# A change to a kernel

A Trainium2 kernel in raw Bass for eight cores. Each change is traced through the code before it is run; then its result is given, and at the end why.

## The inputs

From the reference program:

~~~python
D_MODEL = 1024
BATCH = 16
SEQ = 2048
DEPTH = 2
D_FF = ((8 * D_MODEL // 3 + 255) // 256) * 256
D_CONV = D_MODEL // 2
CONV_WIDTH = 31
D_SHORT = D_MODEL // 4
SHORT_WIDTH = 3
D_POOL = D_MODEL // 4
POOL_WINDOWS = (2, 4, 8, 16)
POOL_GROUPS = len(POOL_WINDOWS)
POOL_GROUP_DIM = D_POOL // POOL_GROUPS
N_BRANCH = 3
IN_COLS = 2 * D_CONV + 3 * D_SHORT + D_POOL + N_BRANCH * D_MODEL
EPS = 1e-6
_SPLITS = list(np.cumsum([D_CONV, D_CONV, D_SHORT, D_SHORT, D_SHORT, D_POOL]).tolist())
def setup_inputs(seed: int = 0) -> dict:
    key = jax.random.key(seed)
    ks = jax.random.split(key, 24)
    def dense(k, shape):
        return jax.random.normal(k, shape, jnp.float32) * (shape[-2] ** -0.5)
    def gain(k, shape, s=0.05):
        return 1.0 + s * jax.random.normal(k, shape, jnp.float32)
    def small(k, shape, s=0.02):
        return s * jax.random.normal(k, shape, jnp.float32)
    return {
        "x": jax.random.normal(ks[0], (BATCH, SEQ, D_MODEL), jnp.float32),
        "norm_ffn1_g": gain(ks[1], (DEPTH, D_MODEL)),
        "ffn1_w_gate": dense(ks[2], (DEPTH, D_MODEL, D_FF)),
        "ffn1_w_up": dense(ks[3], (DEPTH, D_MODEL, D_FF)),
        "ffn1_w_down": dense(ks[4], (DEPTH, D_FF, D_MODEL)),
        "norm_mix_g": gain(ks[5], (DEPTH, D_MODEL)),
        "w_in": dense(ks[6], (DEPTH, D_MODEL, IN_COLS)),
        "conv_dw": jax.random.normal(ks[7], (DEPTH, CONV_WIDTH, D_CONV), jnp.float32) * (CONV_WIDTH ** -0.5),
        "conv_b": small(ks[8], (DEPTH, D_CONV)),
        "conv_ln_g": gain(ks[9], (DEPTH, D_CONV)),
        "conv_ln_b": small(ks[10], (DEPTH, D_CONV)),
        "w_pa": dense(ks[11], (DEPTH, D_CONV, D_MODEL)),
        "short_dw": jax.random.normal(ks[12], (DEPTH, SHORT_WIDTH, D_SHORT), jnp.float32) * (SHORT_WIDTH ** -0.5),
        "w_pb": dense(ks[13], (DEPTH, D_SHORT, D_MODEL)),
        "pool_w": dense(ks[14], (DEPTH, POOL_GROUPS, POOL_GROUP_DIM, POOL_GROUP_DIM)),
        "pool_scale": gain(ks[15], (DEPTH, D_POOL), 0.1),
        "w_pc": dense(ks[16], (DEPTH, D_POOL, D_MODEL)),
        "w_o": dense(ks[17], (DEPTH, D_MODEL, D_MODEL)),
        "norm_ffn2_g": gain(ks[18], (DEPTH, D_MODEL)),
        "ffn2_w_gate": dense(ks[19], (DEPTH, D_MODEL, D_FF)),
        "ffn2_w_up": dense(ks[20], (DEPTH, D_MODEL, D_FF)),
        "ffn2_w_down": dense(ks[21], (DEPTH, D_FF, D_MODEL)),
        "final_norm_g": gain(ks[22], (D_MODEL,)),
    }
~~~

## The kernel

This version passes the check below. Parts that the changes do not touch are left out, as marked.

~~~python
import numpy as np
from contextlib import ExitStack
import concourse.bass as bass
import concourse.mybir as mybir
from concourse.bass_utils import run_bass_kernel_spmd
F32 = mybir.dt.float32
F32R = mybir.dt.float32r
BF16 = mybir.dt.bfloat16
ALU = mybir.AluOpType
AF = mybir.ActivationFunctionType
D_MODEL = 1024
BATCH = 16
SEQ = 2048
DEPTH = 2
D_FF = 2816
FC = D_FF // 128
KC = D_MODEL // 128
EPS = 1e-6
N_CORES = 8
TT = 512
NT = 2
T = TT * NT
HALVES = SEQ // T
FFN_GROUPS = [list(range(0, 11)), list(range(11, 22))]
NS = 8
UCOLS = 2048
CW = 31
HA = CW - 1
HU = 16
HB = 2
PL = 168
NP = DEPTH * PL + 8
P_N1, P_NM, P_N2, P_CW, P_CB, P_LG, P_LB, P_SW, P_PS = 0, 8, 16, 24, 148, 152, 156, 160, 166
NCONST = 32
W_IN_ORDER = [14, 15, 4, 0, 5, 1, 6, 2, 7, 3, 10, 12, 8, 11, 13, 9]
def _kxn_block(w, cidx):
    k = w.shape[0] // 128
    blk = w[:, cidx * 128:(cidx + 1) * 128].reshape(k, 128, 128)
    return np.ascontiguousarray(blk.transpose(1, 0, 2)).reshape(128, k * 128)
# ... lines 40 to 54 left out
def unit_rows(depth):
    rows = {}
    for l in range(depth):
        for stage in (("F", 0, 0, l, 1), ("M1", 0, 0, l), ("M2", 0, 0, l), ("F", 0, 0, l, 2)):
            for u in stage_units(stage):
                rows[u] = len(rows)
    return rows
def unit_cols(u):
    return len(u[3]) * 128 if u[0] == "wd" else UCOLS
# ... lines 64 to 97 left out
def build_poolw(inp, depth):
    pw = np.zeros((128, depth, 256), np.float32)
    for l in range(depth):
        for g in range(4):
            c, gg = g // 2, g % 2
            pw[gg * 64:(gg + 1) * 64, l, c * 128 + gg * 64:c * 128 + (gg + 1) * 64] = inp["pool_w"][l][g]
    return pw
def build_params(inp, depth):
    p = np.zeros((128, NP), np.float32)
    def pc(v):
        return np.ascontiguousarray(np.asarray(v, np.float32).reshape(-1, 128).T)
# ... lines 109 to 123 left out
def build_consts():
    c = np.zeros((128, NCONST), np.float32)
    wins = {(0, 0): 2, (0, 1): 4, (1, 0): 8, (1, 1): 16}
    for ch in range(2):
        for hf in range(2):
            w = wins[(ch, hf)]
            for t in range(16):
                c[hf * 64:(hf + 1) * 64, ch * 16 + t] = 1.0 / min(t + 1, w)
    return c
F, M1, M2 = "F", "M1", "M2"
STAGES = [
# ... lines 135 to 142 left out
]
N_ACT = 2 * len(FFN_GROUPS[0])
N_FIRST = 6
N_SLOT = 2 * (N_ACT + NT * KC)
CONV_OPS = 4 * CW
CONV_PRE = 8
def norm_after(stage):
    kind, s, hf, l = stage[:4]
    if kind == M2:
        return ("f2", s, hf, l)
    if stage[4] == 1:
        return ("mx", s, hf, l)
    return ("f1", s, hf, l + 1) if l + 1 < DEPTH else ("fin", s, hf, l)
def norm_of(stage):
    return ("f%d" % stage[4],) + stage[1:4]
def fresh(i):
    nxt = STAGES[i + 1] if i + 1 < len(STAGES) else None
    return norm_of(nxt) if nxt and nxt[0] == F and nxt[3:] == (0, 1) else None
def carried(i):
    if not i:
        return norm_of(STAGES[0])
    return fresh(i - 1) if STAGES[i - 1][0] == M1 else norm_after(STAGES[i - 1])
def carry_at(i):
    return 1 if i else 3
def gate_steps(i, g):
    n = len(FFN_GROUPS[g])
    nfb = N_FIRST if g == 0 and carried(i) == norm_of(STAGES[i]) else 0
    return ([(f, tt) for tt in range(NT) for f in range(nfb)]
            + [(f, tt) for f in range(nfb, n) for tt in range(NT)])
class Behind:
    def __init__(self, m):
        first, last = STAGES.index((M1,) + m), STAGES.index((M2,) + m)
        self.m = m
        self.stages = [i for i in range(first, last) if STAGES[i][0] == F]
        self.slots = N_SLOT * len(self.stages)
        end = self.slots - 1 if len(self.stages) == 1 else 116
        weight = []
        for i in self.stages:
            first = [2.7] * N_ACT
            if carried(i) is not None:
                first[2:4] = [0.0, 0.0]
            weight += first + [1.65] * (NT * KC) + [2.7] * N_ACT
            weight += [1.65] * (KC + 3) + [0.0] * 4 + [1.65]
        total = sum(weight[:end + 1])
        self.cum, t = [], 0.0
        for w in weight:
            t += w
            self.cum.append(min(CONV_OPS, CONV_PRE + round((CONV_OPS - CONV_PRE) * t / total)))
        self.done = [min(n for n in range(self.slots) if self.cum[n] >= (j + 1) * CW) for j in range(4)]
    def slot(self, i, n):
        return self.stages.index(i) * N_SLOT + n
    def conv(self, n):
        return range(self.cum[n - 1] if n else CONV_PRE, self.cum[n])
    def sums(self, n):
        return [j for j in range(1, 4) if self.done[j] + 1 == n]
    def step(self, n):
        return n - self.done[3] - 1
    def inside(self, step):
        return self.done[3] + 1 + step < self.slots
MIXERS = [st[1:4] for st in STAGES if st[0] == M1]
BEHIND = {m: Behind(m) for m in MIXERS}
def behind(i):
    for m in MIXERS:
        if i in BEHIND[m].stages:
            return BEHIND[m]
    return None
LN_SUM, LN_MM, LN_STAT, LN_RSTD, LN_A0, LN_S0, LN_A1, LN_S1 = 0, 3, 4, 5, 7, 8, 8, 9
class Count:
    def __init__(self, sem, known, step=1):
        self.sem, self.known, self.step = sem, known, step
        self.n, self.seen = 0, {}
    def mark(self, *key):
        self.n += self.step
        assert key not in self.seen, key
        self.seen[key] = self.n
        return self.step
    def at(self, *key):
        return self.known[key] if self.known else 1
class Ring:
    def __init__(self, size, known):
        self.size, self.known, self.turn, self.seen = size, known, [], {}
    def take(self, place, name, *key):
        n = len(self.turn)
        self.turn.append((name, key))
        self.seen[place] = n % self.size
        return n % self.size, (self.turn[n - self.size] if n >= self.size else None)
    def of(self, *place):
        return self.known[place] if self.known else 0
SEMS = ("gate up wd stat win lnmm poolmm tgmm ymm wo "
        "sq silu ln rs aga cg u lnsq lnl lnr aact pp tg "
        "const h act xup halo aa cb sbb u_halo s p r conv lnm lnq lnv lnsub lnap ysum tgs mg fin "
        "acc lns lnvs "
        "params consts poolw x0 x1 xs0 xs1").split()
DMA_SEMS = ("params", "consts", "poolw", "x0", "x1", "xs0", "xs1")
def build_program(depth, known=None):
    known = known or {}
    nc = bass.Bass("TRN2", target_bir_lowering=False)
    rows = unit_rows(depth)
    units = [(i, u) for i, st in enumerate(STAGES) for u in stage_units(st)]
    n_tiles = 2 * HALVES
    xT = nc.dram_tensor("xT", [n_tiles, 128, KC, T], F32, kind="ExternalInput").ap()
    wstream = nc.dram_tensor("wstream", [len(rows), 128, UCOLS], F32, kind="ExternalInput").ap()
    poolw_d = nc.dram_tensor("poolw", [128, depth, 256], F32, kind="ExternalInput").ap()
    params_d = nc.dram_tensor("params", [128, NP], F32, kind="ExternalInput").ap()
    consts_d = nc.dram_tensor("consts", [128, NCONST], F32, kind="ExternalInput").ap()
    yT = nc.dram_tensor("yT", [n_tiles, 128, KC, T], F32, kind="ExternalOutput").ap()
    xs_d = nc.dram_tensor("xs", [2, 128, KC, T], F32, kind="Internal").ap()
    es = ExitStack()
    with es:
        def sb(name, shape, dt):
            return es.enter_context(nc.sbuf_tensor(name, shape, dt))
        x = sb("x", [128, KC, T], F32)
        hs = [sb("h%d" % s, [128, KC, T], BF16) for s in range(2)]
        ring = sb("ring", [128, NS, UCOLS], BF16)
        sc = sb("sc", [128, 4, TT], F32)
        acc = sb("acc", [128, TT], F32)
# ... lines 259 to 261 left out
        lnv = sb("lnv", [128, NT, TT], F32)
        params = sb("params_sb", [128, NP], F32)
        consts = sb("consts_sb", [128, NCONST], F32)
        poolw = sb("poolw_sb", [128, depth, 256], BF16)
        cb2 = sb("cb2", [128, depth, 4], F32)
        ones = sb("ones", [128, 128], F32)
        epsc = sb("epsc", [128, 2], F32)
        a_flat = sb("a", [128, 4 * (T + HA)], F32)
        co_v = sb("co", [128, 4, T], F32)
        R3 = sb("R3", [128, 7168], F32)
        a_act = sb("a_act", [128, 4, T], BF16)
        sbb = sb("sbb", [128, 2, T], BF16)
        pp = sb("pp", [128, 2, T], BF16)
        halo_a = sb("halo_a", [128, 2, depth, 4, HA], F32)
        halo_cb = sb("halo_cb", [128, 2, depth, 2, HB], F32)
        halo_u = sb("halo_u", [128, 2, depth, 2, HU], F32)
        ps = es.enter_context(nc.psum_tensor("ps", [128, 8, TT], F32))
        act_v = R3[:, 0:5632].bitcast(BF16).rearrange("p (f t) -> p f t", f=11)
        a_v = a_flat[:, :].rearrange("p (c t) -> p c t", c=4)
        tgs = [v[:, 0:3 * 2 * TT].rearrange("p (i r t) -> p i r t", i=3, r=2) for v in (R3, a_flat)]
        mg_v = R3[:, 3072:7168].bitcast(BF16).rearrange("p (c t) -> p c t", c=KC)
        cb_v = R3[:, 0:2 * (T + HB)].rearrange("p (c t) -> p c t", c=2)
        s_v = R3[:, 2056:2056 + 2 * TT].rearrange("p (r t) -> p r t", r=2)
        r1_v = R3[:, 0:T + HU]
        r2_v = R3[:, 1040:1040 + T + HU]
        u_v = R3[:, 3080:3080 + 2 * (T + HU)].rearrange("p (c t) -> p c t", c=2)
        p_v = R3[:, 5160:5160 + T].bitcast(BF16).rearrange("p (c t) -> p c t", c=2)
        c16_v = R3[:, 6184:6200]
        corr_v = consts[:, 0:32].rearrange("p (c t) -> p c t", c=2)
        cnt = {nm: Count(es.enter_context(nc.semaphore("s_" + nm)), known.get(nm), 16 if nm in DMA_SEMS else 1)
               for nm in SEMS}
        slot_sem = [es.enter_context(nc.semaphore("s_ring%d" % i)) for i in range(NS)]
        banks = Ring(8, known.get("banks"))
        scr = Ring(4, known.get("scr"))
        accrs = Ring(3, known.get("accrs"))
        used = [None] * len(units)
        used_known = known.get("used")
        def tsl(tt):
            return slice(tt * TT, (tt + 1) * TT)
        def col(c):
            return params[:, c:c + 1]
        def tensor_program(e):
            unit = [0]
            seen_h = set()
            def next_unit(i, kind):
                n = unit[0]
                unit[0] = n + 1
                assert units[n][0] == i and units[n][1][0] == kind, (units[n], i, kind)
                return n
            def loaded(n):
                if used[n] is None:
                    e.wait_ge(slot_sem[n % NS], 16 * (n // NS + 1))
                    used[n] = ()
            def wslot(n, c0):
                return ring[:, n % NS, c0:c0 + 128]
            def take(name, *key):
                b, old = banks.take((name,) + key, name, *key)
                if old is not None:
                    e.wait_ge(cnt[old[0]].sem, cnt[old[0]].at(*old[1]))
                return b
            def stat(nk, tt):
                b = take("ln", nk, tt)
                e.wait_ge(cnt["acc"].sem, cnt["acc"].at(nk, tt, KC - 1))
                e.matmul(ps[:, b, :], ones[:, :].bitcast(F32R), accr[:, accrs.of("acc", nk, tt), :].bitcast(F32R),
                         start=True, stop=True).then_inc(cnt["stat"].sem, cnt["stat"].mark(nk, tt))
            def ln_mm(m, tt):
                for name, free in (("lns", "lnm"), ("lnvs", "lnv")):
                    b = take(free, m, tt)
                    e.wait_ge(cnt[name].sem, cnt[name].at(m, tt, 3))
                    e.matmul(ps[:, b, :], ones[:, :].bitcast(F32R),
                             accr[:, accrs.of(name, m, tt), :].bitcast(F32R), start=True,
                             stop=True).then_inc(cnt["lnmm"].sem, cnt["lnmm"].mark(name, m, tt))
            def with_h(s, nk, n, c0, tt, b):
                loaded(n)
                for kc in range(KC):
                    if (nk, tt, kc) not in seen_h:
                        seen_h.add((nk, tt, kc))
                        e.wait_ge(cnt["h"].sem, cnt["h"].at(nk, tt, kc))
                    mm = e.matmul(ps[:, b, :], wslot(n, c0 + kc * 128), hs[s][:, kc, tsl(tt)],
                                  start=(kc == 0), stop=(kc == KC - 1))
                return mm
            def ffn(i, st):
                s = st[1]
                nk, carry, bh = norm_of(st), carried(i), behind(i)
                slot = 0
                for g, grp in enumerate(FFN_GROUPS):
                    gu = [next_unit(i, "gu") for _ in grp]
                    for k, (f, tt) in enumerate(gate_steps(i, g)):
# ... lines 350 to 355 left out
                        used[gu[f]] = ("up", (i, g, f, NT - 1))
                        if g == 0 and k == carry_at(i) and carry is not None:
                            stat(carry, 1)
                        if bh is not None and bh.step(bh.slot(i, slot)) == LN_MM:
# ... lines 360 to 363 left out
                    for tt in range(NT):
                        for d in range(KC):
                            b = take("xup", i, g, tt, d)
                            loaded(wds[d])
                            for f in range(len(grp)):
                                if d == 0:
                                    e.wait_ge(cnt["act"].sem, cnt["act"].at(i, g, f, tt))
                                mm = e.matmul(ps[:, b, :], wslot(wds[d], f * 128),
                                              act_v[:, f, tsl(tt)], start=(f == 0), stop=(f == len(grp) - 1))
                            mm.then_inc(cnt["wd"].sem, cnt["wd"].mark(i, g, tt, d))
                            if g == 1 and tt == 1 and d == 1:
# ... lines 375 to 381 left out
            def mix_in(i, st):
                m, s = st[1:4], st[1]
                nk, carry, new = ("mx",) + st[1:4], carried(i), fresh(i)
                def chunk(n, o, tt, name, *key):
                    b = take(name, *key)
                    mm = with_h(s, nk, n, o * 1024, tt, b)
                    mm.then_inc(cnt["win"].sem, cnt["win"].mark(name, *key))
                    used[n] = ("win", (name,) + key)
# ... lines 390 to 415 left out
                if i == 1:
                    e.wait_ge(cnt["poolw"].sem, cnt["poolw"].at())
                for c in range(2):
                    for tt in range(NT):
                        b = take("pp", m, c, tt)
                        if tt == 0:
                            e.wait_ge(cnt["p"].sem, cnt["p"].at(m, c))
                        e.matmul(ps[:, b, :], poolw[:, st[3], c * 128:(c + 1) * 128], p_v[:, c, tsl(tt)],
                                 start=True, stop=True).then_inc(cnt["poolmm"].sem, cnt["poolmm"].mark(m, c, tt))
            def mix_out(i, st):
                m, s = st[1:4], st[1]
                nk, carry, bh = ("mx",) + st[1:4], carried(i), BEHIND[m]
                na, nb = [None] * KC, [None] * KC
                def gates(j):
# ... lines 430 to 444 left out
                def ys(j):
                    for tt in range(NT):
                        for k, (src, nk_, off) in enumerate(((a_act, 4, 1024), (sbb, 2, 1536), (pp, 2, 1792))):
# ... lines 448 to 452 left out
                            for kc in range(nk_):
                                if j == 0 and k == 0:
                                    e.wait_ge(cnt["aact"].sem, cnt["aact"].at(m, kc, tt))
                                mm = e.matmul(ps[:, b, :], wslot(nb[j], off + kc * 128), src[:, kc, tsl(tt)],
                                              start=(kc == 0), stop=(kc == nk_ - 1))
                            mm.then_inc(cnt["ymm"].sem, cnt["ymm"].mark(m, j, tt, k))
# ... lines 459 to 465 left out
                for tt in range(NT):
                    for d in range(KC):
                        b = take("xup", i, 0, tt, d)
                        loaded(wos[d // 2])
                        for kc in range(KC):
                            if d == 0:
                                e.wait_ge(cnt["mg"].sem, cnt["mg"].at(m, kc, tt))
                            mm = e.matmul(ps[:, b, :], wslot(wos[d // 2], (d % 2) * 1024 + kc * 128),
                                          mg_v[:, kc, tsl(tt)], start=(kc == 0), stop=(kc == KC - 1))
                        mm.then_inc(cnt["wo"].sem, cnt["wo"].mark(i, tt, d))
                        if tt == 1 and d == 1:
                            stat(norm_after(st), 0)
                for k, n in enumerate(wos):
                    used[n] = ("wo", (i, NT - 1, 2 * k + 1))
            e.wait_ge(cnt["const"].sem, cnt["const"].at("ones"))
            stat(norm_of(STAGES[0]), 0)
            for i, st in enumerate(STAGES):
                (ffn if st[0] == F else mix_in if st[0] == M1 else mix_out)(i, st)
            stat(norm_after(STAGES[-1]), 1)
            assert unit[0] == len(units)
        def scalar_program(e):
            def scratch(place, name, *key):
                k, old = scr.take(place, name, *key)
                if old is not None:
                    e.wait_ge(cnt[old[0]].sem, cnt[old[0]].at(*old[1]))
                return k
            def square(nk, tt, c):
                k = scratch(("sq", nk, tt, c), "acc", nk, tt, max(c, 1))
                e.activation(out=sc[:, k, :], in_=x[:, c, tsl(tt)], func=AF.Square).then_inc(
                    cnt["sq"].sem, cnt["sq"].mark(nk, tt, c))
            def squares_of_new(stage, tt):
                i = STAGES.index(stage)
                nm = "x%d" % tt
                for c in range(KC):
                    e.wait_ge(cnt[nm].sem, cnt[nm].at(i, c if i == 0 and tt == 0 else 0))
                    square(norm_of(stage), tt, c)
            def rstd(nk, tt):
                e.wait_ge(cnt["stat"].sem, cnt["stat"].at(nk, tt))
                e.activation(out=rs[:, tt, :], in_=ps[:, banks.of("ln", nk, tt), :], func=AF.Ln, bias=epsc[:, 0:1],
                             scale=1.0 / D_MODEL).then_inc(cnt["ln"].sem, cnt["ln"].mark(nk, tt))
                e.wait_ge(cnt["ln"].sem, cnt["ln"].at(nk, tt))
                e.activation(out=rs[:, tt, :], in_=rs[:, tt, :], func=AF.Exp, scale=-0.5).then_inc(
                    cnt["rs"].sem, cnt["rs"].mark(nk, tt))
            def ln_square(m, j):
                for tt in range(NT):
                    for jj in ((0, 1) if j == 1 else (j,)):
                        e.wait_ge(cnt["conv"].sem, cnt["conv"].at(m, jj, CW - 1))
                        k = scratch(("lnsq", m, tt, jj), "lnvs", m, tt, j)
                        e.activation(out=sc[:, k, :], in_=co_v[:, jj, tsl(tt)], func=AF.Square).then_inc(
                            cnt["lnsq"].sem, cnt["lnsq"].mark(m, tt, jj))
            def ln_rstd(m, tt):
                e.wait_ge(cnt["lnv"].sem, cnt["lnv"].at(m, tt))
                e.activation(out=lnv[:, tt, :], in_=lnv[:, tt, :], func=AF.Ln, bias=epsc[:, 1:2],
                             scale=1.0).then_inc(cnt["lnl"].sem, cnt["lnl"].mark(m, tt))
                e.wait_ge(cnt["lnl"].sem, cnt["lnl"].at(m, tt))
                e.activation(out=lnv[:, tt, :], in_=lnv[:, tt, :], func=AF.Exp, scale=-0.5).then_inc(
                    cnt["lnr"].sem, cnt["lnr"].mark(m, tt))
            def ln_silu(m, tt):
                pb = m[2] * PL
                for j in range(4):
                    e.wait_ge(cnt["lnap"].sem, cnt["lnap"].at(m, j, tt))
                    e.activation(out=a_act[:, j, tsl(tt)], in_=co_v[:, j, tsl(tt)], func=AF.Silu,
                                 bias=col(pb + P_LB + j), scale=col(pb + P_LG + j)).then_inc(
                        cnt["aact"].sem, cnt["aact"].mark(m, j, tt))
            def ln_behind(bh, n):
                for j in bh.sums(n):
                    ln_square(bh.m, j)
                if bh.step(n) == LN_RSTD:
                    ln_rstd(bh.m, 0)
                    ln_rstd(bh.m, 1)
                if bh.step(n) == LN_S0:
                    ln_silu(bh.m, 0)
                if bh.step(n) == LN_S1:
                    ln_silu(bh.m, 1)
            def ffn(i, st):
                nk, carry, bh, nxt = norm_of(st), carried(i), behind(i), norm_after(st)
                slot = 0
                for g, grp in enumerate(FFN_GROUPS):
                    for k, (f, tt) in enumerate(gate_steps(i, g)):
# ... lines 545 to 548 left out
                        if g == 0 and i == 0 and k == 0:
                            squares_of_new(st, 1)
                        if g == 0 and k == carry_at(i) and carry is not None:
                            rstd(carry, 1)
                        if bh is not None:
# ... lines 554 to 565 left out
            def mix_in(i, st):
                m, l = st[1:4], st[3]
                carry, new = carried(i), fresh(i)
                def evac(name, out, func, *key, **kw):
                    e.wait_ge(cnt["win"].sem, cnt["win"].at(name, *key))
                    e.activation(out=out, in_=ps[:, banks.of(name, *key), :], func=func, **kw).then_inc(
                        cnt[name].sem, cnt[name].mark(*key))
                def new_squares(tt, c0, c1):
                    nm = "x%d" % tt
                    e.wait_ge(cnt[nm].sem, cnt[nm].at(i + 1, 0))
                    for c in range(c0, c1):
                        square(new, tt, c)
# ... lines 578 to 599 left out
                for c in range(2):
                    for tt in range(NT):
                        e.wait_ge(cnt["poolmm"].sem, cnt["poolmm"].at(m, c, tt))
                        e.activation(out=pp[:, c, tsl(tt)], in_=ps[:, banks.of("pp", m, c, tt), :], func=AF.Copy,
                                     scale=col(l * PL + P_PS + c)).then_inc(cnt["pp"].sem, cnt["pp"].mark(m, c, tt))
            def mix_out(i, st):
                m = st[1:4]
                carry, bh, nxt = carried(i), BEHIND[m], norm_after(st)
                if not bh.inside(LN_SUM):
                    ln_square(m, 3)
# ... lines 610 to 613 left out
                                e.wait_ge(cnt["conv"].sem, cnt["conv"].at(m, 3, CW - 1))
                            if j > 1:
                                e.wait_ge(cnt["mg"].sem, cnt["mg"].at(m, j - 2, tt))
                            e.wait_ge(cnt["tgmm"].sem, cnt["tgmm"].at(m, j, tt, k))
                            e.activation(out=tgs[j % 2][:, k, tt, :], in_=ps[:, banks.of("tg", m, j, tt, k), :],
                                         func=AF.Tanh, scale=0.5).then_inc(
                                cnt["tg"].sem, cnt["tg"].mark(m, j, tt, k))
                        if j == 1 and tt == 0 and not bh.inside(LN_S0):
                            ln_silu(m, 0)
                        if j == 1 and tt == 1 and not bh.inside(LN_S1):
                            ln_silu(m, 1)
                    if j == 0:
                        if not bh.inside(LN_RSTD):
                            ln_rstd(m, 0)
                            ln_rstd(m, 1)
                        if carry is not None:
                            rstd(carry, 1)
                for tt in range(NT):
                    for d in range(KC):
                        e.wait_ge(cnt["xup"].sem, cnt["xup"].at(i, 0, tt, d))
                        square(nxt, tt, d)
                        if tt == 1 and d == 1:
                            rstd(nxt, 0)
            e.wait_ge(cnt["params"].sem, cnt["params"].at())
            e.wait_ge(cnt["const"].sem, cnt["const"].at("eps"))
            squares_of_new(STAGES[0], 0)
            rstd(norm_of(STAGES[0]), 0)
            for i, st in enumerate(STAGES):
                (ffn if st[0] == F else mix_in if st[0] == M1 else mix_out)(i, st)
            rstd(norm_after(STAGES[-1]), 1)
        def vector_program(e):
            def apply(nk, tt, c0=0, c1=KC):
                name, s, hf, l = nk
                gcol = {"f1": l * PL + P_N1, "mx": l * PL + P_NM, "f2": l * PL + P_N2, "fin": depth * PL}[name]
                e.wait_ge(cnt["rs"].sem, cnt["rs"].at(nk, tt))
                for c in range(c0, c1):
                    if name == "fin":
                        e.scalar_tensor_tensor(out=x[:, c, tsl(tt)], in0=x[:, c, tsl(tt)], scalar=col(gcol + c),
                                               in1=rs[:, tt, :], op0=ALU.mult, op1=ALU.mult).then_inc(
                            cnt["fin"].sem, cnt["fin"].mark(nk, tt, c))
                    else:
                        e.scalar_tensor_tensor(out=hs[s][:, c, tsl(tt)], in0=x[:, c, tsl(tt)], scalar=col(gcol + c),
                                               in1=rs[:, tt, :], op0=ALU.mult, op1=ALU.mult).then_inc(
                            cnt["h"].sem, cnt["h"].mark(nk, tt, c))
            def conv(m, n):
                j, k = n // CW, n % CW
                w = col(m[2] * PL + P_CW + n)
                if k == 0:
                    op = e.tensor_scalar(co_v[:, j, :], a_v[:, j, 0:T], w, cb2[:, m[2], j:j + 1], op0=ALU.mult,
                                         op1=ALU.add)
                else:
                    e.wait_ge(cnt["conv"].sem, cnt["conv"].at(m, j, k - 1))
                    op = e.scalar_tensor_tensor(out=co_v[:, j, :], in0=a_v[:, j, k:k + T], scalar=w,
                                                in1=co_v[:, j, :], op0=ALU.mult, op1=ALU.add)
                op.then_inc(cnt["conv"].sem, cnt["conv"].mark(m, j, k))
# ... lines 669 to 681 left out
            def ln_apply(m, tt):
                e.wait_ge(cnt["lnr"].sem, cnt["lnr"].at(m, tt))
                for j in range(4):
                    e.tensor_tensor(out=co_v[:, j, tsl(tt)], in0=co_v[:, j, tsl(tt)], in1=lnm[:, tt, :],
                                    op=ALU.subtract).then_inc(cnt["lnsub"].sem, cnt["lnsub"].mark(m, j, tt))
                for j in range(4):
                    e.wait_ge(cnt["lnsub"].sem, cnt["lnsub"].at(m, j, tt))
                    e.tensor_tensor(out=co_v[:, j, tsl(tt)], in0=co_v[:, j, tsl(tt)], in1=lnv[:, tt, :],
                                    op=ALU.mult).then_inc(cnt["lnap"].sem, cnt["lnap"].mark(m, j, tt))
            def run_behind(bh, n):
                for c in bh.conv(n):
                    conv(bh.m, c)
                if bh.step(n) == LN_STAT:
                    ln_stat(bh.m, 0)
                    ln_stat(bh.m, 1)
                if bh.step(n) == LN_A0:
                    ln_apply(bh.m, 0)
                if bh.step(n) == LN_A1:
                    ln_apply(bh.m, 1)
            def ffn(i, st):
                nk, carry, bh, nxt = norm_of(st), carried(i), behind(i), norm_after(st)
                slot = 0
                for g, grp in enumerate(FFN_GROUPS):
                    for k, (f, tt) in enumerate(gate_steps(i, g)):
                        e.wait_ge(cnt["silu"].sem, cnt["silu"].at(i, g, f, tt))
                        e.wait_ge(cnt["up"].sem, cnt["up"].at(i, g, f, tt))
                        e.tensor_tensor(out=act_v[:, f, tsl(tt)], in0=sc[:, scr.of("silu", i, g, f, tt), :],
                                        in1=ps[:, banks.of("act", i, g, f, tt), :], op=ALU.mult).then_inc(
                            cnt["act"].sem, cnt["act"].mark(i, g, f, tt))
                        if g == 0 and k == carry_at(i) + 1 and carry is not None:
                            apply(carry, 1, 0, 4)
                        if g == 0 and k == carry_at(i) + 2 and carry is not None:
                            apply(carry, 1, 4, 8)
                        if bh is not None:
                            run_behind(bh, bh.slot(i, slot))
                        slot += 1
                    for tt in range(NT):
                        for d in range(KC):
                            e.wait_ge(cnt["wd"].sem, cnt["wd"].at(i, g, tt, d))
                            e.scalar_tensor_tensor(out=x[:, d, tsl(tt)], in0=ps[:, banks.of("xup", i, g, tt, d), :],
                                                   scalar=0.5, in1=x[:, d, tsl(tt)], op0=ALU.mult,
                                                   op1=ALU.add).then_inc(cnt["xup"].sem, cnt["xup"].mark(i, g, tt, d))
                            if g == 1 and tt == 1 and 3 <= d < 7:
                                apply(nxt, 0, 2 * (d - 3), 2 * (d - 2))
                            if bh is not None:
                                run_behind(bh, bh.slot(i, slot))
                            slot += 1
            def mix_in(i, st):
                m, s, half, l = st[1:4], st[1], st[2], st[3]
                carry, new = carried(i), fresh(i)
                pb = l * PL
                before = [st_ for st_ in STAGES[:i] if st_[0] == M2]
                if before:
                    e.wait_ge(cnt["mg"].sem, cnt["mg"].at(before[-1][1:4], KC - 1, NT - 1))
                for j in range(4):
# ... lines 737 to 748 left out
                def tick(op):
                    op.then_inc(cnt["r"].sem, cnt["r"].mark(m, rn[0]))
                    rn[0] += 1
                def after_tick():
                    e.wait_ge(cnt["r"].sem, cnt["r"].at(m, rn[0] - 1))
                W = T + HU
# ... lines 755 to 796 left out
                def value(j, tt):
                    e.wait_ge(cnt["aga"].sem, cnt["aga"].at(m, j, tt))
                    e.wait_ge(cnt["win"].sem, cnt["win"].at("aa", m, j, tt))
                    e.scalar_tensor_tensor(out=a_v[:, j, HA + tt * TT:HA + (tt + 1) * TT],
                                           in0=sc[:, scr.of("aga", m, j, tt), :], scalar=1.0,
                                           in1=ps[:, banks.of("aa", m, j, tt), :], op0=ALU.add,
                                           op1=ALU.mult).then_inc(cnt["aa"].sem, cnt["aa"].mark(m, j, tt))
                    if tt == NT - 1 and half == 0:
                        e.wait_ge(cnt["aa"].sem, cnt["aa"].at(m, j, tt))
                        e.tensor_copy(halo_a[:, s, l, j, :], a_v[:, j, T:T + HA])
                value(0, 0)
                value(1, 0)
                if carry is not None:
                    apply(carry, 1, 0, 4)
                value(2, 0)
                if carry is not None:
                    apply(carry, 1, 4, 8)
                value(3, 0)
                pool_sums(0, False)
# ... lines 816 to 831 left out
                def product(c, tt):
                    e.wait_ge(cnt["cg"].sem, cnt["cg"].at(m, c, tt))
                    e.wait_ge(cnt["win"].sem, cnt["win"].at("cb", m, c, tt))
                    e.tensor_tensor(out=cb_v[:, c, HB + tt * TT:HB + (tt + 1) * TT], in0=sc[:, scr.of("cg", m, c, tt), :],
                                    in1=ps[:, banks.of("cb", m, c, tt), :], op=ALU.mult).then_inc(
                        cnt["cb"].sem, cnt["cb"].mark(m, c, tt))
                    if tt == NT - 1 and half == 0:
                        e.wait_ge(cnt["cb"].sem, cnt["cb"].at(m, c, tt))
                        e.tensor_copy(halo_cb[:, s, l, c, :], cb_v[:, c, T:T + HB])
# ... lines 841 to 854 left out
                def short_out(c, tt):
                    e.wait_ge(cnt["s"].sem, cnt["s"].at(m, c, tt, 2))
                    e.wait_ge(cnt["win"].sem, cnt["win"].at("sbb", m, c, tt))
                    e.tensor_tensor(out=sbb[:, c, tsl(tt)], in0=s_v[:, tt, :], in1=ps[:, banks.of("sbb", m, c, tt), :],
                                    op=ALU.mult).then_inc(cnt["sbb"].sem, cnt["sbb"].mark(m, c, tt))
                n = 0
                e.wait_ge(cnt["halo"].sem, cnt["halo"].at("a", m, 3))
                for c in range(2):
# ... lines 863 to 866 left out
                    if c == 0 and new is not None:
                        apply(new, 0)
                    for tt in range(NT):
                        short_conv(c, tt)
# ... lines 871 to 874 left out
            def mix_out(i, st):
                m = st[1:4]
                carry, bh, nxt = carried(i), BEHIND[m], norm_after(st)
                if not bh.inside(LN_STAT):
                    ln_stat(m, 0)
# ... lines 880 to 884 left out
                if carry is not None:
                    apply(carry, 1)
                for j in range(KC):
                    tgj = tgs[j % 2]
                    for tt in range(NT):
# ... lines 890 to 900 left out
                        e.wait_ge(cnt["tgs"].sem, cnt["tgs"].at(m, j, tt))
                        e.tensor_tensor(out=mg_v[:, j, tsl(tt)], in0=tgj[:, 0, tt, :], in1=tgj[:, 2, tt, :],
                                        op=ALU.add).then_inc(cnt["mg"].sem, cnt["mg"].mark(m, j, tt))
                for tt in range(NT):
                    nm = "x%d" % tt
                    if i in x_loads:
                        e.wait_ge(cnt[nm].sem, cnt[nm].at(i, 0))
                    for d in range(KC):
                        e.wait_ge(cnt["wo"].sem, cnt["wo"].at(i, tt, d))
                        e.scalar_tensor_tensor(out=x[:, d, tsl(tt)], in0=ps[:, banks.of("xup", i, 0, tt, d), :],
                                               scalar=0.5, in1=x[:, d, tsl(tt)], op0=ALU.mult, op1=ALU.add).then_inc(
                            cnt["xup"].sem, cnt["xup"].mark(i, 0, tt, d))
                        if tt == 1 and d >= 4:
                            apply(nxt, 0, 2 * (d - 4), 2 * (d - 3))
            e.memset(ones[:, :], 1.0).then_inc(cnt["const"].sem, cnt["const"].mark("ones"))
            e.memset(epsc[:, 0:1], EPS).then_inc(cnt["const"].sem, cnt["const"].mark("eps1"))
            e.memset(epsc[:, 1:2], 4.0 * EPS).then_inc(cnt["const"].sem, cnt["const"].mark("eps"))
            e.wait_ge(cnt["params"].sem, cnt["params"].at())
            e.wait_ge(cnt["consts"].sem, cnt["consts"].at())
            for l in range(depth):
                e.tensor_scalar(cb2[:, l, :], params[:, l * PL + P_CB:l * PL + P_CB + 4], 2.0, None,
                                op0=ALU.mult).then_inc(cnt["const"].sem, cnt["const"].mark("cb2", l))
            e.wait_ge(cnt["const"].sem, cnt["const"].at("cb2", depth - 1))
            apply(norm_of(STAGES[0]), 0)
            for i, st in enumerate(STAGES):
                (ffn if st[0] == F else mix_in if st[0] == M1 else mix_out)(i, st)
            apply(norm_after(STAGES[-1]), 1)
        def gpsimd_program(e):
            issued = [0]
            last_sum = [None]
            def issue():
                n = issued[0]
                if n >= len(units):
                    return
                issued[0] = n + 1
                if n >= NS:
                    name, key = used_known[n - NS] if used_known else ("up", (0, 0, 0, 0))
                    e.wait_ge(cnt[name].sem, cnt[name].at(*key))
                cols = unit_cols(units[n][1])
                e.dma_start(out=ring[:, n % NS, 0:cols], in_=wstream[rows[units[n][1]]][:, 0:cols]).then_inc(
                    slot_sem[n % NS], 16)
            def rounded(place, *key):
                k, old = accrs.take(place, *key)
                if old is not None:
                    e.wait_ge(cnt[old[0]].sem, cnt[old[0]].at(*old[1]))
                return accr[:, k, :].bitcast(F32R)
            def add_square(nk, tt, c):
                if c == 0:
                    return
                a = sc[:, scr.of("sq", nk, tt, 0), :] if c == 1 else acc[:, :]
                out = acc[:, :] if c < KC - 1 else rounded(("acc", nk, tt), "stat", nk, tt)
                e.wait_ge(cnt["sq"].sem, cnt["sq"].at(nk, tt, c))
                if last_sum[0] is not None:
                    e.wait_ge(cnt["acc"].sem, cnt["acc"].at(*last_sum[0]))
                e.tensor_tensor(out=out, in0=a, in1=sc[:, scr.of("sq", nk, tt, c), :], op=ALU.add).then_inc(
                    cnt["acc"].sem, cnt["acc"].mark(nk, tt, c))
                last_sum[0] = (nk, tt, c)
            def ln_sums(m, j):
                for tt in range(NT):
                    e.wait_ge(cnt["conv"].sem, cnt["conv"].at(m, j, CW - 1))
                    if j > 1:
                        e.wait_ge(cnt["lns"].sem, cnt["lns"].at(m, tt, j - 1))
                    a = co_v[:, 0, tsl(tt)] if j == 1 else lnm[:, tt, :]
                    out = lnm[:, tt, :] if j < 3 else rounded(("lns", m, tt), "lnmm", "lns", m, tt)
                    e.tensor_tensor(out=out, in0=a, in1=co_v[:, j, tsl(tt)], op=ALU.add).then_inc(
                        cnt["lns"].sem, cnt["lns"].mark(m, tt, j))
                    e.wait_ge(cnt["lnsq"].sem, cnt["lnsq"].at(m, tt, j))
                    if j > 1:
                        e.wait_ge(cnt["lnvs"].sem, cnt["lnvs"].at(m, tt, j - 1))
                    a = sc[:, scr.of("lnsq", m, tt, 0), :] if j == 1 else lnv[:, tt, :]
                    out = lnv[:, tt, :] if j < 3 else rounded(("lnvs", m, tt), "lnmm", "lnvs", m, tt)
                    e.tensor_tensor(out=out, in0=a, in1=sc[:, scr.of("lnsq", m, tt, j), :], op=ALU.add).then_inc(
                        cnt["lnvs"].sem, cnt["lnvs"].mark(m, tt, j))
            def ffn(i, st):
                bh, nxt = behind(i), norm_after(st)
                slot = 0
                for g, grp in enumerate(FFN_GROUPS):
                    for k, (f, tt) in enumerate(gate_steps(i, g)):
                        if tt == NT - 1:
                            issue()
                        if g == 0 and i == 0 and k == 0:
                            for c in range(KC):
                                add_square(norm_of(st), 1, c)
                        if bh is not None:
                            for j in bh.sums(bh.slot(i, slot)):
                                ln_sums(bh.m, j)
                        slot += 1
                    for tt in range(NT):
                        for d in range(KC):
                            if g == 1:
                                add_square(nxt, tt, d)
                            if bh is not None:
                                for j in bh.sums(bh.slot(i, slot)):
                                    ln_sums(bh.m, j)
                            if tt == NT - 1:
                                issue()
                            slot += 1
            def mix_in(i, st):
                new = fresh(i)
                for k in range(8):
                    issue()
                    if new is not None and k < 4:
                        add_square(new, 0, 2 * k)
                        add_square(new, 0, 2 * k + 1)
                    if new is not None and k == 6:
                        for c in range(KC):
                            add_square(new, 1, c)
            def mix_out(i, st):
                m = st[1:4]
                if not BEHIND[m].inside(LN_SUM):
                    ln_sums(m, 3)
                for j in range(KC):
                    issue()
                    issue()
                for tt in range(NT):
                    for d in range(KC):
                        add_square(norm_after(st), tt, d)
                        if tt == NT - 1 and d % 2:
                            issue()
            e.dma_start(out=poolw[:, :, :], in_=poolw_d).then_inc(cnt["poolw"].sem, cnt["poolw"].mark())
            for n in range(NS):
                issue()
            for c in range(KC):
                add_square(norm_of(STAGES[0]), 0, c)
            for i, st in enumerate(STAGES):
                (ffn if st[0] == F else mix_in if st[0] == M1 else mix_out)(i, st)
            assert issued[0] == len(units)
        x_users = [i for i, st in enumerate(STAGES) if st[0] != M1]
        x_moves = [(a, b) for a, b in zip(x_users, x_users[1:]) if STAGES[a][1:3] != STAGES[b][1:3]]
        x_loads = [b for a, b in x_moves]
        def sync_program(e):
            def store(i, tt):
                st = STAGES[i]
                nm = "xs%d" % tt
                nk = norm_after(st)
                if nk[0] == "fin":
                    e.wait_ge(cnt["fin"].sem, cnt["fin"].at(nk, tt, KC - 1))
                    to = yT[st[1] * HALVES + st[2], :, :, tsl(tt)]
                else:
                    e.wait_ge(cnt["xup"].sem, cnt["xup"].at(i, 1, tt, KC - 1))
                    to = xs_d[st[1], :, :, tsl(tt)]
                e.dma_start(out=to, in_=x[:, :, tsl(tt)]).then_inc(cnt[nm].sem, cnt[nm].mark(i))
            def load(i, tt):
                st = STAGES[i]
                nm = "x%d" % tt
                src = xT[st[1] * HALVES + st[2]] if st[0] == F else xs_d[st[1]]
                e.dma_start(out=x[:, :, tsl(tt)], in_=src[:, :, tsl(tt)]).then_inc(cnt[nm].sem, cnt[nm].mark(i, 0))
            for c in range(KC):
                e.dma_start(out=x[:, c, tsl(0)], in_=xT[0, :, c, tsl(0)]).then_inc(cnt["x0"].sem, cnt["x0"].mark(0, c))
            e.dma_start(out=params[:, :], in_=params_d).then_inc(cnt["params"].sem, cnt["params"].mark())
            e.dma_start(out=consts[:, :], in_=consts_d).then_inc(cnt["consts"].sem, cnt["consts"].mark())
            load(0, 1)
            for a, b in x_moves:
                for tt in range(NT):
                    store(a, tt)
                    nk = norm_after(STAGES[a])
                    if nk[0] != "fin":
                        e.wait_ge(cnt["h"].sem, cnt["h"].at(nk, tt, KC - 1))
                    e.wait_ge(cnt["xs%d" % tt].sem, cnt["xs%d" % tt].at(a))
                    load(b, tt)
            for tt in range(NT):
                store(len(STAGES) - 1, tt)
            for tt in range(NT):
                e.wait_ge(cnt["xs%d" % tt].sem, cnt["xs%d" % tt].at(len(STAGES) - 1))
        block = es.enter_context(nc.Block())
        block.tensor(tensor_program)
        block.scalar(scalar_program)
        block.vector(vector_program)
        block.gpsimd(gpsimd_program)
        block.sync(sync_program)
    counts = {nm: c.seen for nm, c in cnt.items()}
    counts["banks"], counts["scr"], counts["accrs"], counts["used"] = banks.seen, scr.seen, accrs.seen, used
    return nc, counts
def _to_tiles(xc):
    nseq = xc.shape[0]
    v = xc.reshape(nseq, HALVES, T, KC, 128)
    v = v.transpose(0, 1, 4, 3, 2)
    return np.ascontiguousarray(v).reshape(nseq * HALVES, 128, KC, T)
def _from_tiles(yt, nseq):
    v = yt.reshape(nseq, HALVES, 128, KC, T).transpose(0, 1, 4, 3, 2)
    return np.ascontiguousarray(v).reshape(nseq, SEQ, D_MODEL)
def kernel(**inputs):
# ... lines 1083 to 1086 left out
    pw = build_poolw(inp, DEPTH)
    params = build_params(inp, DEPTH)
    consts = build_consts()
    _, counts = build_program(DEPTH)
    nc, _ = build_program(DEPTH, counts)
    in_maps = []
    for i in range(N_CORES):
        xt = _to_tiles(x[i * seq_per_core:(i + 1) * seq_per_core])
        in_maps.append({"xT": xt, "wstream": ws, "poolw": pw, "params": params, "consts": consts})
    res = run_bass_kernel_spmd(nc, in_maps, core_ids=list(range(N_CORES)))
    outs = [_from_tiles(np.asarray(r["yT"]), seq_per_core) for r in res.results]
    return np.concatenate(outs, axis=0).astype(np.float32)
~~~

## The check

Each version is built for the chip and then run in the instruction-level simulator with its race detector on. The run must end, and the outputs must be finite and agree with the reference within bounds. A version can fail by a data race, a semaphore race, a deadlock, NaN or inf, wrong values, a read of memory that it has not written, or a refusal by the build. The simulator fills memory that was never written with NaN and refuses most reads of bytes that still belong to an earlier tile.

## Change 1, to the kernel above

~~~diff
--- before.py
+++ after.py
@@ -163,10 +163,12 @@
         return norm_of(STAGES[0])
     return fresh(i - 1) if STAGES[i - 1][0] == M1 else norm_after(STAGES[i - 1])
 def carry_at(i):
-    return 1 if i else 3
+    return 1 if i else 2
 def gate_steps(i, g):
     n = len(FFN_GROUPS[g])
-    nfb = N_FIRST if g == 0 and carried(i) == norm_of(STAGES[i]) else 0
+    nfb = 0
+    if g == 0 and carried(i) == norm_of(STAGES[i]):
+        nfb = N_FIRST if i else 4
     return ([(f, tt) for tt in range(NT) for f in range(nfb)]
             + [(f, tt) for f in range(nfb, n) for tt in range(NT)])
 class Behind:
@@ -290,6 +292,8 @@
         corr_v = consts[:, 0:32].rearrange("p (c t) -> p c t", c=2)
         cnt = {nm: Count(es.enter_context(nc.semaphore("s_" + nm)), known.get(nm), 16 if nm in DMA_SEMS else 1)
                for nm in SEMS}
+        first_sem = [[es.enter_context(nc.semaphore("s_first%d_%d" % (tt, c))) for c in range(KC // 2)]
+                     for tt in range(NT)]
         slot_sem = [es.enter_context(nc.semaphore("s_ring%d" % i)) for i in range(NS)]
         banks = Ring(8, known.get("banks"))
         scr = Ring(4, known.get("scr"))
@@ -495,9 +499,11 @@
                     cnt["sq"].sem, cnt["sq"].mark(nk, tt, c))
             def squares_of_new(stage, tt):
                 i = STAGES.index(stage)
-                nm = "x%d" % tt
                 for c in range(KC):
-                    e.wait_ge(cnt[nm].sem, cnt[nm].at(i, c if i == 0 and tt == 0 else 0))
+                    if i == 0 and c % 2 == 0:
+                        e.wait_ge(first_sem[tt][c // 2], 16)
+                    if i and c == 0:
+                        e.wait_ge(cnt["x%d" % tt].sem, cnt["x%d" % tt].at(i, 0))
                     square(norm_of(stage), tt, c)
             def rstd(nk, tt):
                 e.wait_ge(cnt["stat"].sem, cnt["stat"].at(nk, tt))
@@ -634,10 +640,10 @@
                         square(nxt, tt, d)
                         if tt == 1 and d == 1:
                             rstd(nxt, 0)
-            e.wait_ge(cnt["params"].sem, cnt["params"].at())
             e.wait_ge(cnt["const"].sem, cnt["const"].at("eps"))
             squares_of_new(STAGES[0], 0)
             rstd(norm_of(STAGES[0]), 0)
+            e.wait_ge(cnt["params"].sem, cnt["params"].at())
             for i, st in enumerate(STAGES):
                 (ffn if st[0] == F else mix_in if st[0] == M1 else mix_out)(i, st)
             rstd(norm_after(STAGES[-1]), 1)
@@ -978,9 +984,6 @@
                     for k, (f, tt) in enumerate(gate_steps(i, g)):
                         if tt == NT - 1:
                             issue()
-                        if g == 0 and i == 0 and k == 0:
-                            for c in range(KC):
-                                add_square(norm_of(st), 1, c)
                         if bh is not None:
                             for j in bh.sums(bh.slot(i, slot)):
                                 ln_sums(bh.m, j)
@@ -1017,11 +1020,16 @@
                         add_square(norm_after(st), tt, d)
                         if tt == NT - 1 and d % 2:
                             issue()
-            e.dma_start(out=poolw[:, :, :], in_=poolw_d).then_inc(cnt["poolw"].sem, cnt["poolw"].mark())
-            for n in range(NS):
-                issue()
+            issue()
             for c in range(KC):
                 add_square(norm_of(STAGES[0]), 0, c)
+            issue()
+            issue()
+            e.dma_start(out=poolw[:, :, :], in_=poolw_d).then_inc(cnt["poolw"].sem, cnt["poolw"].mark())
+            for c in range(KC):
+                add_square(norm_of(STAGES[0]), 1, c)
+            for n in range(3, NS):
+                issue()
             for i, st in enumerate(STAGES):
                 (ffn if st[0] == F else mix_in if st[0] == M1 else mix_out)(i, st)
             assert issued[0] == len(units)
@@ -1045,11 +1053,15 @@
                 nm = "x%d" % tt
                 src = xT[st[1] * HALVES + st[2]] if st[0] == F else xs_d[st[1]]
                 e.dma_start(out=x[:, :, tsl(tt)], in_=src[:, :, tsl(tt)]).then_inc(cnt[nm].sem, cnt[nm].mark(i, 0))
-            for c in range(KC):
-                e.dma_start(out=x[:, c, tsl(0)], in_=xT[0, :, c, tsl(0)]).then_inc(cnt["x0"].sem, cnt["x0"].mark(0, c))
+            def first_load(tt):
+                for c in range(0, KC, 2):
+                    e.dma_start(out=x[:, c:c + 2, tsl(tt)], in_=xT[0, :, c:c + 2, tsl(tt)]).then_inc(
+                        first_sem[tt][c // 2], 16)
+            first_load(0)
             e.dma_start(out=params[:, :], in_=params_d).then_inc(cnt["params"].sem, cnt["params"].mark())
             e.dma_start(out=consts[:, :], in_=consts_d).then_inc(cnt["consts"].sem, cnt["consts"].mark())
-            load(0, 1)
+            e.wait_ge(slot_sem[1], 16)
+            first_load(1)
             for a, b in x_moves:
                 for tt in range(NT):
                     store(a, tt)
~~~

### Trace

1. The diff, hunk by hunk.
   - `carry_at(0)` goes from 3 to 2. It places `stat`, `rstd` and `apply` of tile 1 among the gate steps of stage 0.
   - `gate_steps(0, 0)`: `nfb` goes from 6 to 4. It reorders the (f, tt) steps on all four compute queues.
   - `first_sem`: 2 x 4 new semaphores.
   - `squares_of_new`: stage 0 waits on `first_sem[tt][c // 2]` at 16 instead of x0 or x1.
   - The ACT wait on params moves below the first `rstd`.
   - The Pool queue's `add_square(norm_of(st), 1, c)` leaves `ffn` for the preamble. The preamble becomes unit 0, sums of tile 0, units 1 and 2, poolw, sums of tile 1, units 3 to 7.
   - `sync_program`: x[:, c:c+2, tt] arrives in four DMAs per tile. Tile 1 is sent after `e.wait_ge(slot_sem[1], 16)`.

2. Semaphores. The names in SEMS number 10 + 13 + 22 + 3 + 7 = 55. With 8 ring and 8 first semaphores that is 71, below the 256 on the core, of which some are reserved. Each `first_sem` gets one DMA and so one increment of 16, and the wait is for 16. The Trainium skill says that only the full 16 means all data landed, and that two DMAs in flight on one semaphore can satisfy a wait early; here no two share one. Closed.

3. x0 and x1 lose their stage 0 marks. Does a wait still ask for key (0, c)? `new_squares` asks for (i + 1, 0) with i at least 1. Vector `mix_out` asks only for `i in x_loads`, and those are second members of moves, never stage 0. `squares_of_new` asks only when `i` is nonzero. The printed lines hold no request for a missing key. Their counts now start at 16 with the first `load(b, tt)`, and `at` follows the marks of the first build.

4. Who orders vector reads of x tile 0? `apply` waits on `rs`; `rstd` waits on `stat`; `stat` waits on `acc(nk, 0, 7)`; the sums wait on `sq`; each square stands behind a `first_sem` wait for its pair of chunks. All eight chunks are covered. The operands match: x[:, c:c+2, 512 columns] against xT[0, :, c:c+2, 512 columns], both F32, so the sync queue casts nothing.

5. The params wait on ACT. The first `rstd` reads `epsc[:, 0:1]`, written by a vector memset that precedes the `eps` mark awaited by ACT. No params column is read by the squares or by `rstd`. The `wait_ge` on params still precedes every stage. Closed.

6. Does the new Pool order block itself? Unit 0 is issued, then `add_square(.., 0, c)` needs `sq(.., 0, c)`. ACT makes these from the tile 0 loads, which wait on no weight. Units 1 and 2 go out with no wait since n < 8. Sync then sees `slot_sem[1]` reach 16 and sends tile 1.
   Tile 1 sums need `sq(.., 1, c)`, issued by ACT at k == 0 in `ffn`. Lines 545 to 548 and 350 to 355 (the gate, up and silu instructions) are left out; that step is (f 0, tt 0) and needs unit 0, already issued, and h of tile 0.
   Tensor reaches `stat(carry, 1)` at k == 2, after steps with f = 0, 1, 2, so units 0, 1 and 2. All three are issued before the tile 1 sums. No cycle here.

7. Scratch ring of 4. If each silu takes one turn, turns 0 to 7 are tile 0 squares, 8 the silu of k = 0, 9 to 16 tile 1 squares, 17 the silu of k = 1. The square at turn 12 takes the slot of turn 8 and waits on `act` of k = 0, which vector gives from step 0. The square at turn 13 (c = 4) takes the slot of turn 9 and waits on `acc(.., 1, 1)`, which Pool gives from squares 0 and 1. This moves on.

8. The sync wait `slot_sem[1]` >= 16: can unit 9, which adds the next 16, disturb it? Unit 9 waits for the use of unit 1, recorded by `used[gu[f]] = ("up", (i, g, f, NT - 1))`, a tile 1 step. Its h comes from x tile 1, which loads after this very wait. Ordered.

9. Steps of stage 0, group 0, with n = 11 and nfb = 4. `carried(0)` is `norm_of(STAGES[0])`, so the test holds. The list is k = 0..3: (0,0), (1,0), (2,0), (3,0); k = 4: (0,1); k = 5: (1,1); k = 6, 7: (2,1), (3,1); then (4,0), (4,1), and so on. The last step is k = 21, (10,1). The first step on tile 1 is k = 4.

10. Where does vector write h of tile 1? The lines are `if g == 0 and k == carry_at(i) + 1` with `apply(carry, 1, 0, 4)`, and `if g == 0 and k == carry_at(i) + 2` with `apply(carry, 1, 4, 8)`. With `carry_at(0) = 2` these are k = 3 and k = 4. Within a step they come after `e.wait_ge(cnt["silu"].sem, ...)`, `e.wait_ge(cnt["up"].sem, ...)` and the `act` product of that same step.
    Before the change: carry_at 3 gave k = 4 and 5, while tile 1 began at k = 6. Both applies stood ahead of the first tile 1 step.

11. Now at k = 4: is chunk 4 of h tile 1 available to tensor? Vector's step 4 first waits for `up(0, 0, 0, 1)`. That product is over all eight chunks of hs tile 1: `with_h` runs `for kc in range(KC)` and waits `cnt["h"].at(nk, tt, kc)` at the first sight of each chunk. Chunks 0 to 3 come at vector's k = 3. Chunks 4 to 7 are the instructions behind vector's wait at k = 4.
    Could another place mark h (nk, 1, 4)? Vector's preamble calls only `apply(norm_of(STAGES[0]), 0)`. `mark` asserts each key once, so the key belongs to the k = 4 call. The call of `with_h` in `ffn` is left out, yet it is the printed reader of hs, and the gate and up projections of tile 1 cannot be formed without chunks 4 to 7.

12. The cycle: tensor at k = 4 waits for h (nk, 1, 4); vector waits at k = 4 for the silu and up of (0, 1), which tensor has still to compute; the h instruction is later in vector's in-order program. ACT stops for the gate result of that step. No data timing or DMA arrival can break this.

13. Do other stages share it? For i > 0, `carry_at` stays 1, the applies stand at k = 2 and 3, and `nfb` stays 6 where the carried norm is the stage's own. Tile 1 then begins at k = 6, so those are unaffected. The cycle is in stage 0 alone, the first to run.

14. Weighing. The first loads, the new semaphores, the Pool preamble and the params wait all close. The chunk 4 to 7 `apply`, one step too late for `nfb = 4`, blocks on every schedule in the first group of the first stage. Nothing found earlier in the run is a race. The forecast is a hang with tensor and vector waiting on each other.

Verdict before the run: it deadlocks (chance of passing: 3 in 100).

### Result

The version deadlocked.

~~~text
DeadlockException: Deadlock detected!
simulate(): machine quiescent with 5 timeline(s) still parked — deadlock:
  Core 0: PE waits for DVE, DVE waits for ACT, ACT waits for PE.
  Core 0: PE is stuck at I-138 (EventSemaphore, just before kernel.py:344): s_h (Sem124) is 12 and must be >= 13. DVE I-35207 (TensorScalarPtr, kernel.py:661) would add 1, but comes 4 instructions after I-35203, where DVE is stuck; 371 more instructions would add to it.
  Core 0: DVE is stuck at I-35203 (EventSemaphore, just before kernel.py:714): s_silu (Sem111) is 4 and must be >= 5. ACT I-29726 (Activation, kernel.py:553) would add 1, but comes 1 instruction after I-29725, where ACT is stuck; 699 more instructions would add to it.
  Core 0: ACT is stuck at I-29725 (EventSemaphore, just before kernel.py:553): s_gate (Sem100) is 4 and must be >= 5. PE I-145 (Matmult, kernel.py:344) would add 1, but comes 7 instructions after I-138, where PE is stuck; 699 more instructions would add to it.
  Core 0: SP is stuck at I-47447 (EventSemaphore, just before kernel.py:1050): s_xup (Sem126) is 0 and must be >= 24. DVE I-35263 (TensorScalarPtr, kernel.py:727) would add 1, but comes 60 instructions after I-35203, where DVE is stuck; 639 more instructions would add to it.
  Core 0: PL is stuck at I-44311 (EventSemaphore, just before kernel.py:946): s_up (Sem101) is 4 and must be >= 5. PE I-154 (Matmult, kernel.py:344) would add 1, but comes 16 instructions after I-138, where PE is stuck; 699 more instructions would add to it.
~~~

## Trying a fix

Steps 10 to 12 found it: PE's s_h at 12 of 13 is chunk 4 of tile 1; DVE's s_silu and ACT's s_gate stop at 4 of 5, step k = 4. Both applies must precede k = 4; `carry_at(0) = 1` keeps `nfb = 4`, whereas `nfb = 5` retreats.

~~~diff
--- before.py
+++ after.py
@@ -164,5 +164,5 @@
     return fresh(i - 1) if STAGES[i - 1][0] == M1 else norm_after(STAGES[i - 1])
 def carry_at(i):
-    return 1 if i else 2
+    return 1
 def gate_steps(i, g):
     n = len(FFN_GROUPS[g])
~~~

The applies now stand at k = 2 and 3, before the first tile 1 step at k = 4. The stat at k = 1 needs the tile 1 sums, whose squares ACT issues at k = 0; Pool waits on nothing later for them. Scratch turns keep their order, and the bank taken by the stat is freed by `ln`. The remaining risk is a left-out line or a race that the deadlock hid. Chance of passing: 90 in 100.

The patched version passed the check.

The run confirms that both applies at k = 2 and 3, ahead of k = 4, end the deadlock, and the check found nothing hidden behind it; the patched version was not run on a chip. The patch cures the fault and keeps `nfb = 4`. It gives up one gate step of stage 0 that stood ahead of the tile 1 `stat` and `rstd`. No other place needs mending, and the other hunks were not run alone.

## Why change 1 failed

The deciding rule, from the code and the message, is that a wait cannot be met by an instruction queued behind a wait depending on it. Before the change `carry_at(0) = 3` and `nfb = 6` protected the same `apply` lines: applies at k = 4 and 5, tile 1 from k = 6. The Trainium skill names unsatisfiable semaphore waits as a cause of hangs, so a chip would hang too (not run).

The trace in hindsight. The forecast was right, and steps 9 to 12 decided it. Step 11 has one slip: Vector "first waits for `up(0, 0, 0, 1)`". The silu wait comes first in the code, and the message shows DVE stuck there; steps 10 and 12 have it right. Step 11 inferred the `with_h` call from left-out `ffn` lines, and step 7 assumed one scratch turn per silu. The result confirms the h wait, and the pass of the patched version settles in the simulator the doubts over `first_sem`, the Pool preamble and the moved params wait.

To carry over. When a change moves the first use of carried data earlier, or its production later, check for each piece that the instruction producing it is not queued behind a wait for results that need that piece. It may stand in the same step, if it comes ahead of those waits.
